# A change to a kernel

A Trainium2 kernel in Tile for eight cores. Each change is traced through the code before it is run; then its result is given, and at the end why.

## The inputs

From the reference program:

~~~python
D_MODEL = 2048
BATCH = 1
SEQ = 256
DEPTH = 1
CHUNK = 64
N_META = 16
D_MIX = D_MODEL
D_POOL = D_MIX // 2
POOL_WINDOWS = (2, 4, 8, 16)
N_POOL_GROUPS = len(POOL_WINDOWS)
POOL_GROUP = D_POOL // N_POOL_GROUPS
D_ATT = D_MIX - D_POOL
HEAD_DIM = 128
N_HEADS = D_ATT // HEAD_DIM
D_IN = D_POOL + 3 * D_ATT + N_HEADS
D_FF = ((8 * D_MODEL // 3 + 255) // 256) * 256
Q_BLOCK = 128
EPS = 1e-6
kernel_name = "hymba_pool_fox_macaron_block"
_drawn_inputs = setup_float32
def setup_float32(seed: int = 0) -> dict:
    key = jax.random.key(0)
    ks = jax.random.split(key, 20)
    f32 = jnp.float32
    def nrm(k, shape, s):
        return jax.random.normal(k, shape, f32) * s
    def gain(k, shape):
        return 1.0 + 0.05 * jax.random.normal(k, shape, f32)
    return {
        "x": jax.random.normal(ks[0], (BATCH, SEQ, D_MODEL), f32),
        "meta_tokens": nrm(ks[1], (N_META, D_MODEL), 1.0),
        "ffn1_norm": gain(ks[2], (DEPTH, D_MODEL)),
        "ffn1_w_gate": nrm(ks[3], (DEPTH, D_MODEL, D_FF), D_MODEL ** -0.5),
        "ffn1_w_up": nrm(ks[4], (DEPTH, D_MODEL, D_FF), D_MODEL ** -0.5),
        "ffn1_w_down": nrm(ks[5], (DEPTH, D_FF, D_MODEL), D_FF ** -0.5),
        "mix_norm": gain(ks[6], (DEPTH, D_MODEL)),
        "w_in": nrm(ks[7], (DEPTH, D_MODEL, D_IN), D_MODEL ** -0.5),
        "b_forget": jax.random.uniform(ks[8], (DEPTH, N_HEADS), f32, minval=1.0, maxval=5.0),
        "q_norm": gain(ks[9], (DEPTH, HEAD_DIM)),
        "k_norm": gain(ks[10], (DEPTH, HEAD_DIM)),
        "pool_w": nrm(ks[11], (DEPTH, N_POOL_GROUPS, POOL_GROUP, POOL_GROUP), POOL_GROUP ** -0.5),
        "pool_scale": 1.0 + 0.1 * jax.random.normal(ks[12], (DEPTH, D_POOL), f32),
        "w_out": nrm(ks[13], (DEPTH, D_MIX, D_MODEL), D_MIX ** -0.5),
        "ffn2_norm": gain(ks[14], (DEPTH, D_MODEL)),
        "ffn2_w_gate": nrm(ks[15], (DEPTH, D_MODEL, D_FF), D_MODEL ** -0.5),
        "ffn2_w_up": nrm(ks[16], (DEPTH, D_MODEL, D_FF), D_MODEL ** -0.5),
        "ffn2_w_down": nrm(ks[17], (DEPTH, D_FF, D_MODEL), D_FF ** -0.5),
    }
def setup_float32(seed=0):
    import zlib
    import numpy as np
    out = dict(_drawn_inputs(seed))
    spreads = {}
    factors = {'q_norm': 6.121, 'k_norm': 6.045, 'ffn2_norm': 3.357}
    for name, (base, spread) in spreads.items():
        noise = np.random.default_rng([zlib.crc32(name.encode()), seed]).standard_normal(out[name].shape)
        drawn = base * np.exp(spread * noise) if base else spread * noise
        out[name] = __import__('jax').numpy.asarray(drawn.astype(out[name].dtype))
    for name, factor in factors.items():
        out[name] = (out[name] * factor).astype(out[name].dtype)
    return out
def setup_inputs():
    return {k: jnp.asarray(v).astype(jnp.bfloat16) for k, v in setup_float32(0).items()}
~~~

## The kernel

This version passes the check below. Parts that the changes do not touch are left out, as marked.

~~~python
import ml_dtypes
import numpy as np
import concourse.bass as bass
import concourse.tile as tile
from concourse import masks, mybir
BF = mybir.dt.bfloat16
F32 = mybir.dt.float32
AF = mybir.ActivationFunctionType
OP = mybir.AluOpType
ET = mybir.EngineType
CORES = ("core_a", "core_b", "hbm")
GROUPS = [list(range(8))]
D = 2048
T = 272
NM = 16
S = 256
FF = 704
EPS = 1e-6
BIG = 1e30
KT = 16
HO = (0, 144)
HW = (144, 128)
LN_EXP = "natural_log_exp_and_others"
SILU = "silu_and_others"
def input_shard_spec():
    return {
        "ffn1_w_gate": (None, None, CORES),
        "ffn1_w_up": (None, None, CORES),
        "ffn1_w_down": (None, CORES, None),
        "ffn2_w_gate": (None, None, CORES),
        "ffn2_w_up": (None, None, CORES),
        "ffn2_w_down": (None, None, CORES),
        "w_out": (None, None, CORES),
    }
# ... lines 35 to 43 left out
    for core in range(8):
# ... lines 45 to 59 left out
def kernel(tc, ins, outs):
    nc = tc.nc
    with tc.manual_schedule(engines={ET.PE, ET.Activation, ET.DVE, ET.SP}):
        _body(tc, nc, ins, outs[0])
def _body(tc, nc, ins, out):
    pe, dve, act, pool, sp = nc.tensor, nc.vector, nc.scalar, nc.gpsimd, nc.sync
    pid = sp.partition_id()
# ... lines 67 to 70 left out
    SYNC = mybir.DependencyInfo(mybir.DependencyClass.Sync, mybir.DependencyReason.DATA)
    last = []
    def wload(o, i, after=None, depth=3, q=None):
        x = (q or sp).dma_start(out=o, in_=i)
        if depth and len(last) >= depth:
            tc.add_manual_dep(x.ins, last[-depth].ins.name, SYNC, reason="pace")
        if after is not None:
            tc.add_manual_dep(x.ins, after.ins.name, SYNC, reason="turn")
        last.append(x)
    def sload(o, i):
        sp.dma_start(out=o, in_=i)
# ... lines 82 to 86 left out
    ):
        xrow = sb.tile([128, 2, D], BF, name="xrow", tag="late")
        xmeta = sb.tile([16, D], BF, name="xmeta", tag="lateh")
        nrm = sb.tile([16, 128], BF, name="nrm")
        xv = ins["x"][0].rearrange("(b p) d -> p b d", p=128)
        def load_x(c, q=None):
            cs = slice(c * 512, c * 512 + 512)
            wload(xrow[:, :, cs], xv[:, :, cs], depth=0, q=q)
# ... lines 95 to 98 left out
        hidr = sb.tile([128, 40 * S], BF, name="hidr")
        warm = hidr[:, 0:512]
        dve.memset(warm, 0.0)
        ident = sb.tile([128, 128], BF, name="ident")
        masks.make_identity(nc, ident[:])
        ident = ident[:]
        ones = sb.tile([128, 128], BF, name="ones")
        dve.memset(ones[:], 1.0)
        onesf = sb.tile([128, 128], F32, name="onesf")
        dve.memset(onesf[:], 1.0)
        epst = sb.tile([128, 1], F32, name="epst")
        dve.memset(epst[:], EPS)
        eps2 = sb.tile([128, 1], F32, name="eps2")
        dve.memset(eps2[:], EPS * EPS)
        ssq = sb.tile([128, 11], F32, name="ssq")
        dve.memset(ssq[:], 0.0)
        wf = sb.tile([128, 2, 9], BF, name="wf")
        dve.memset(wf[:], 0.0)
        sq1 = sb.tile([128, 9], BF, name="sq1")
        dve.memset(sq1[:], 0.0)
        dve.memset(sq1[:, 8:9], 1.0)
        gu = {}
        def gu_tiles(n):
            gu[n] = [sb.tile([128, 4, 2 * FF], BF, name=f"{n}_gu{c}", tag=f"wgu{c}") for c in range(4)]
            g = ins[n + "_w_gate"][0].rearrange("(k p) f -> p k f", p=128)
            u = ins[n + "_w_up"][0].rearrange("(k p) f -> p k f", p=128)
            return g, u
        g1_, u1_ = gu_tiles("ffn1")
        def load_gu(n, gv, uv, c, grp, depth):
            t = gu[n][c]
            kd = slice(c * 4, c * 4 + 4)
            if grp == 0:
                wload(t[:, :, 320:FF], gv[:, kd, 320:FF], depth=depth)
                wload(t[:, :, FF + 320 :], uv[:, kd, 320:FF], depth=depth)
            else:
                wload(t[:, :, FF : FF + 320], uv[:, kd, 0:320], depth=depth)
                wload(t[:, :, 0:320], gv[:, kd, 0:320], depth=depth)
        load_x(1)
        for kk in (slice(0, 2), slice(2, 4)):
            wload(gu["ffn1"][0][:, kk, 320:FF], g1_[:, kk, 320:FF], depth=0)
            wload(gu["ffn1"][0][:, kk, FF + 320 :], u1_[:, kk, 320:FF], depth=0)
        load_x(2)
        load_x(3)
        load_gu("ffn1", g1_, u1_, 1, 0, 0)
        for c in range(2, 4):
            load_gu("ffn1", g1_, u1_, c, 0, 0)
        for c in range(2):
            load_gu("ffn1", g1_, u1_, c, 1, 0)
        xsl = sb.tile([128, 2, 256], BF, name="xsl")
        xslm = sb.tile([16, 256], BF, name="xslm")
        sload(xsl[:], ins["x"][0, :, bass.ds(pid * 256, 256)].rearrange("(b p) d -> p b d", p=128))
        sload(xslm[:], ins["meta_tokens"][:, bass.ds(pid * 256, 256)])
        sload(wf[:, :, 0:8], ins["w_in"][0, bass.ds(pid * 256, 256), 4096:4104].rearrange("(m p) f -> p m f", p=128))
        for c in range(2, 4):
            load_gu("ffn1", g1_, u1_, c, 1, 0)
        rows = sb.tile([16, 128], BF, name="rows")
# ... lines 155 to 160 left out
        wd1 = sb.tile([128, 5, D], BF, name="wd1", tag="wd1")
        wd1h = sb.tile([64, D], BF, name="wd1h", tag="wd1h")
        wd1v = ins["ffn1_w_down"][0]
        wload(wd1h[:], wd1v[640:704])
        for j in (3, 4, 0, 1, 2):
            wload(wd1[:, j], wd1v[j * 128 : j * 128 + 128])
        def dn_tiles(n, tag):
            return (
                sb.tile([128, 5, 8, 256], BF, name=tag, tag=tag),
                sb.tile([64, 8, 256], BF, name=tag + "h", tag=tag + "h"),
            )
        def load_dn(n, tiles):
            w = ins[n + "_w_down"][0].rearrange("(r f) c -> f r c", r=8)
            for j in range(5):
                wload(tiles[0][:, j], w[j * 128 : j * 128 + 128])
            wload(tiles[1][:], w[640:704])
        bfr = sb.tile([1, 1], BF, name="bfr")
        sload(bfr[:], ins["b_forget"][:, bass.ds(pid, 1)])
        selt = sb.tile([72, 384], F32, name="selt")
        sload(selt[:], d_sel[bass.ds(pid, 1), :, :].rearrange("o p t -> p (o t)"))
        maskt = sb.tile([128, 144 + T], BF, name="maskt")
        sload(maskt[:], d_mask[:, :])
        bandt = sb.tile([128, 4, 128], BF, name="bandt")
        sload(bandt[:], d_band[bass.ds(pid, 1), :, :, :].rearrange("o p b t -> p (o b) t"))
        def warmup(n):
            for _ in range(n):
                p = ps.tile([128, 512], F32, name="pwarm", tag="acc")
                pe.matmul(p[:], warm[:, 0:128], warm, start=True, stop=True)
        warmup(6)
        gT = sb.tile([128, 16], F32, name="gT")
        p0 = pt.tile([128, 16], BF, name="p0", tag="t")
        pe.transpose(p0[:], nrm[:], ident[0:16, 0:16])
        dve.tensor_copy(gT[:], p0[:])
        xT = sb.tile([128, KT, T], BF, name="xT", tag="xT")
        p0 = pt.tile([128, KT, 16], BF, name="pmeta", tag="t")
        for k in range(KT):
            pe.transpose(p0[:, k, :], xmeta[:, k * 128 : k * 128 + 128], ident[0:16, 0:16])
        dve.tensor_tensor(xT[:, :, 0:16], p0[:], gT[:].unsqueeze(2).to_broadcast([128, KT, 16]), op=OP.mult)
        def trans_chunk(c, fill=0):
            for k in range(c * 4, c * 4 + 4):
                trans(k, fill)
        def trans(k, fill=0):
            if True:
                ks = slice(k * 128, k * 128 + 128)
                p = pt.tile([128, S], BF, name="ptx", tag="t")
                pe.transpose(p[:, 0:128], xrow[:, 0, ks], ident)
                pe.transpose(p[:, 128:256], xrow[:, 1, ks], ident)
                warmup(fill)
                if k % 2 == 0:
                    dve.tensor_scalar(xT[:, k, 16:], p[:], gT[:, k : k + 1], None, op0=OP.mult)
                else:
                    act.activation(xT[:, k, 16:], p[:], AF.Copy, scale=gT[:, k : k + 1])
        def gcol(i):
            return 640 if i < 0 else i * 128
        def ucol(i):
            return 768 + i * 128
        colA = [gcol(3), gcol(4), ucol(2), ucol(3), ucol(4)]
        accA = []
        def mm_chunk(c, ks=range(4)):
            for k in (c * 4 + i for i in ks):
                for i, col in enumerate(colA):
                    pe.matmul(accA[i][:], gu["ffn1"][c][:, k - c * 4, col : col + 128], xT[:, k, :], start=k == 0, stop=k == KT - 1)
        junk = sb.tile([128, D], BF, name="junk", tag="wo")
        def xsq(b, q):
            cs = slice(q * 512, q * 512 + 512)
            i = 3 + b * 4 + q
            act.activation(junk[:, cs], xrow[:, b, cs], AF.Square, accum_out=ssq[:, i : i + 1])
        trans_chunk(0, 1)
        trans_chunk(1, 0)
        accA += [ps.tile([128, T], F32, name=f"accA{i}", tag="acc") for i in range(5)]
        junk2 = sb.tile([16, D], BF, name="junk2", tag="pw")
        for k in range(8):
            mm_chunk(k // 4, (k % 4,))
            trans(k + 8)
            if k % 2:
                xsq(0, k // 2)
                xsq(1, k // 2)
            if k == 1:
                dve.scalar_tensor_tensor(junk2[:], xmeta[:], 1.0, xmeta[:], op0=OP.mult, op1=OP.mult, accum_out=ssq[0:16, 0:1])
        dve.tensor_reduce(ssq[:, 1:3], ssq[:, 3:11].rearrange("p (b q) -> p b q", q=4), axis=mybir.AxisListType.X, op=OP.add)
        mm_chunk(2)
        act.activation(ssq[:, 0:3], ssq[:, 0:3], AF.Ln, scale=1.0 / D, bias=epst[:, 0:1])
        act.activation(ssq[:, 0:3], ssq[:, 0:3], AF.Exp, scale=-0.5)
        act.preload_act_table_set(SILU)
        mm_chunk(3, range(0, 1))
        rb1 = sb.tile([128, T], F32, name="rb1")
        prb = pt.tile([128, T], F32, name="prb", tag="t")
        for col, n_, idx in ((0, 16, 0), (16, 128, 1), (144, 128, 2)):
            dg = wk.tile([128, 128], F32, name="dg", tag=("z", "rr", "sc")[idx], bufs=1)
            dve.tensor_scalar(dg[0:n_, 0:n_], ident[0:n_, 0:n_], ssq[0:n_, idx : idx + 1], None, op0=OP.mult)
            pe.matmul(prb[:, col : col + n_], onesf[0:n_, :], dg[0:n_, 0:n_], start=True, stop=True)
        dve.tensor_copy(rb1[:], prb[:])
        mm_chunk(3, range(1, 4))
        lo, hi = slice(0, 64), slice(64, 128)
        def proj(n, col, rhs, W, ks=range(KT), p=None):
            if p is None:
                p = ps.tile([128, W], F32, name="pgu", tag="acc")
            for k in ks:
                pe.matmul(p[:], gu[n][k // 4][:, k % 4, col : col + 128], rhs(k), start=k == ks_first, stop=k == ks_last)
            return p
        ks_first, ks_last = 0, KT - 1
        def sw(cc, dst, src, sem):
            inc = cc.remote_dma_broadcast_einops(dst, src, remote_sem=sem, repeat="R p f -> S p R f")
            cc.wait_inc(sem, inc, acquire=[dst])
            return cc.last_trigger
        hid = hidr[:].rearrange("p (j r t) -> p j r t", j=5, r=8)
        def xchg(side, h, m):
            o = side * 4352 + (m * 1152 if h == 0 else 2304 + m * 1024)
            return hidr[:, o : o + 8 * HW[h]].rearrange("p (r t) -> p r t", r=8)
        hgA = sb.tile([128, 2, 8, 144], BF, name="hgA")
        hgB = sb.tile([128, 2, 8, 128], BF, name="hgB")
        hgh = (hgA, hgB)
        stA = sb.tile([72, 144], F32, name="stA")
        stB = sb.tile([72, 128], F32, name="stB")
        sth = (stA, stB)
        class Glu:
            def __init__(self, cc, rb, W, off, sems, nm):
                self.cc, self.rb, self.W, self.off, self.sems, self.nm = cc, rb, W, off, sems, nm
                self.g = {}
                self.u = {}
                self.trig = None
            def _u(self, i):
                if i not in self.u:
                    self.u[i] = wk.tile([128, self.W], BF, name=f"u{self.nm}", tag="u", bufs=7)
                return self.u[i]
            def gate(self, i, p):
                self.g[i] = wk.tile([128, self.W], BF, name=f"g{self.nm}", tag="g", bufs=4)
                dve.tensor_tensor(self.g[i][:], p[:], self.rb[:], op=OP.mult)
            def up(self, i, p):
                dve.tensor_tensor(self._u(i)[hi], p[lo], self.rb[lo], op=OP.mult)
                dve.tensor_tensor(self._u(i + 1)[lo], p[hi], self.rb[hi], op=OP.mult)
            def mixed(self, p):
                self.g[5] = wk.tile([128, self.W], BF, name=f"gh{self.nm}", tag="gh", bufs=2)
                dve.tensor_tensor(self.g[5][lo], p[lo], self.rb[lo], op=OP.mult)
                dve.tensor_tensor(self._u(0)[lo], p[hi], self.rb[hi], op=OP.mult)
            def make(self, i, o):
                n_ = 128 if i < 5 else 64
                s1 = wk.tile([128, self.W], BF, name="s1", tag="s1")
                act.activation(s1[0:n_], self.g[i][0:n_], AF.Silu)
                dve.tensor_tensor(o[0:n_], s1[0:n_], self.u[i][0:n_], op=OP.mult)
            def send(self, i):
                n_ = 128 if i < 5 else 64
                hm = wk.tile([128, self.W], BF, name="hm", tag="hm", bufs=3)
                self.make(i, hm)
                cs = slice(self.off, self.off + self.W)
                dst = hid[:, i, :, cs] if i < 5 else hidh[:, :, cs]
                self.trig = sw(self.cc, dst, hm[0:n_], self.sems[i])
        h0T = sb.tile([128, 2, T], BF, name="h0T")
        hgain = sb.tile([128, 2, T], F32, name="hgain")
        h1T = sb.tile([128, 2, T], F32, name="h1T")
        hgs = sb.tile([128, 2, T], BF, name="hgs")
        sqs = sb.tile([128, 2, T], BF, name="sqs")
        gc = sb.tile([128, 16], F32, name="gc")
        gqk = sb.tile([128, 1], F32, name="gqk")
        bcol = sb.tile([128, 1], F32, name="bcol")
        wi = sb.tile([128, 4, KT, 128], BF, name="wi", tag="late")
        wid = ins["w_in"][0].rearrange("(k p) f -> p k f", p=128)
        hm1 = sb.tile([128, 6, T], BF, name="hm1")
        with tc.collective(replica_groups=GROUPS, shared_outs=[hidr[:], hgA[:], hgB[:], stA[:], stB[:]], sems=12) as cc:
            sems = cc.sems
            x1 = lambda k: xT[:, k, :]
            G = Glu(cc, rb1, T, 0, None, "1")
# ... lines 323 to 328 left out
            G.make(4, hm1[:, 4, :])
            G.mixed(proj("ffn1", gcol(-1), x1, T))
            G.make(5, hm1[:, 5, :])
            G.up(0, proj("ffn1", ucol(0), x1, T))
            G.gate(0, proj("ffn1", gcol(0), x1, T))
            G.make(0, hm1[:, 0, :])
            for m in range(2):
                ms = slice(m * 128, m * 128 + 128)
                p = pt.tile([128, T], BF, name="ptx", tag="t")
# ... lines 338 to 347 left out
            pw = sb.tile([128, 4, 2, 256], BF, name="pw", tag="pw")
            wload(pw[:], ins["pool_w"][0].rearrange("g (m p) c -> p g m c", p=128))
            wo = sb.tile([128, KT, 256], BF, name="wo", tag="wo")
# ... lines 351 to 353 left out
            for c, col in enumerate((1024, 2048, 3072, 0)):
                for kk in range(2):
                    k8 = slice(kk * 8, kk * 8 + 8)
                    wload(wi[:, c, k8], wid[:, k8, bass.ds(pid * 128 + col, 128)])
            p = pt.tile([128, 16], BF, name="pgc", tag="t")
            pe.transpose(p[:], rows[:], ident[0:16, 0:16])
            dve.tensor_copy(gc[:], p[:])
            ghalf = sb.tile([128, 2], F32, name="ghalf")
# ... lines 362 to 365 left out
            p = pt.tile([128, 1], F32, name="pb", tag="t")
            pe.matmul(p[:], ones[0:1, :], bfr[0:1, 0:1], start=True, stop=True)
            dve.tensor_copy(bcol[:], p[:])
            def down1(h, m, mid=None):
                W = HW[h]
                cs = slice(HO[h], HO[h] + W)
                nb = 3 if h == 0 else 4
                banks = [ps.tile([128, nb, W], F32, name=f"pd{h}{m}", tag="acc") for _ in range(0, 8, nb)]
                snd = xchg(0, h, m)
                full = (3, 4, 0, 1, 2)
                def one(d, j):
                    o = banks[d // nb][:, d % nb, :]
                    col = slice(d * 256 + m * 128, d * 256 + m * 128 + 128)
                    final = d % nb == nb - 1 or d == 7
                    if j < 5:
                        pe.matmul(o, wd1[:, j, col], hm1[:, j, cs], start=False, stop=final and j == full[-1])
                    else:
                        pe.matmul(o, wd1h[:, col], hm1[0:64, 5, cs], start=d % nb == 0, stop=False)
                def evac(b):
                    lo_, hi_ = b * nb, min(8, b * nb + nb)
                    src = banks[b][:, 0 : hi_ - lo_, :]
                    if b == 1:
                        act.copy(snd[:, lo_:hi_], src)
                    else:
                        dve.tensor_copy(snd[:, lo_:hi_], src)
                for d in range(8):
                    one(d, 5)
                if (h, m) == (0, 0):
                    for part in (full[0:4], full[4:]):
                        for d in range(8):
                            for j in part:
                                one(d, j)
                    for b in range(len(banks)):
                        evac(b)
                else:
                    for b in range(len(banks)):
                        for d in range(b * nb, min(8, b * nb + nb)):
                            for j in full:
                                one(d, j)
                        evac(b)
                        if b == 0 and mid is not None:
                            mid()
                sem = sems[2 * h + m]
                dst = xchg(1, h, m)
                inc = cc.remote_dma_broadcast_einops(dst, snd, remote_sem=sem, rearrange="R p S w -> S p R w")
                cc.wait_inc(sem, inc, acquire=[dst])
            def sum1(h, m):
                p = pt.tile([128, HW[h]], F32, name="psum1", tag="t")
                rcv = xchg(1, h, m)
                for r in range(8):
                    pe.matmul(p[:], ident, rcv[:, r, :], start=r == 0, stop=r == 7)
                return fin1(h, m, p)
            def fin1(h, m, p):
                cs = slice(HO[h], HO[h] + HW[h])
                dve.scalar_tensor_tensor(hgs[:, m, cs], p[:], ghalf[:, m : m + 1], hgain[:, m, cs], op0=OP.mult, op1=OP.add)
                tg = sw(cc, hgh[h][:, m], hgs[:, m, cs], sems[6 + 3 * h + m])
                dve.scalar_tensor_tensor(h1T[:, m, cs], p[:], 0.5, h0T[:, m, cs], op0=OP.mult, op1=OP.add)
                act.activation(sqs[:, m, cs], h1T[:, m, cs], AF.Square)
                dve.tensor_scalar(hgain[:, m, cs], h1T[:, m, cs], gc[:, 2 + m : 3 + m], None, op0=OP.mult)
                return tg
            def stat1(h):
                cs = slice(HO[h], HO[h] + HW[h])
                p = pt.tile([9, HW[h]], F32, name="pst", tag="t")
                for m in range(2):
                    pe.matmul(p[:], wf[:, m, :], hgs[:, m, cs], start=m == 0, stop=False)
                for m in range(2):
                    pe.matmul(p[:], sq1[:], sqs[:, m, cs], start=False, stop=m == 1)
                sts = wk.tile([9, HW[h]], F32, name="sts", tag="sts")
                act.copy(sts[:], p[:])
                inc = cc.remote_dma_broadcast_einops(sth[h][:], sts[:], remote_sem=sems[8 + 3 * h], repeat="R p f -> S (R p) f")
                cc.wait_inc(sems[8 + 3 * h], inc, acquire=[sth[h][:]])
                return cc.last_trigger
            pwT = sb.tile([128, 4, 2, 256], BF, name="pwT")
            def fold1():
                for b in range(2):
                    p = pt.tile([128, 2, 2, 256], BF, name="ppw", tag="t")
                    for g in range(2):
                        for dd in range(2):
                            for m in range(2):
                                pe.transpose(p[:, g, dd, m * 128 : m * 128 + 128], pw[:, 2 * b + g, m, dd * 128 : dd * 128 + 128], ident)
                    dve.tensor_tensor(
                        pwT[:, 2 * b : 2 * b + 2].rearrange("p g d c -> p (g d) c"), p[:].rearrange("p g d c -> p (g d) c"),
                        gc[:, 8 + 4 * b : 12 + 4 * b].unsqueeze(2).to_broadcast([128, 4, 256]), op=OP.mult,
                    )
            def fold2(g):
                p = ps.tile([128, 2, 256], F32, name="pfold", tag="acc")
                for m in range(2):
                    for dd in range(2):
                        pe.matmul(p[:, m, :], pwT[:, g, dd, m * 128 : m * 128 + 128], wo[:, 2 * g + dd, :], start=dd == 0, stop=dd == 1)
                act.copy(wo[:, 2 * g : 2 * g + 2, :], p[:])
            down1(0, 0)
            down1(0, 1)
            sum1(0, 0)
            down1(1, 0)
            fold1()
            sum1(0, 1)
            down1(1, 1, lambda: stat1(0))
            g2_, u2_ = gu_tiles("ffn2")
            def load_gu2(grp, depth, after=None):
                for c in range(4):
                    t = gu["ffn2"][c]
                    for h in range(2):
                        k2 = slice(h * 2, h * 2 + 2)
                        kd = slice(c * 4 + h * 2, c * 4 + h * 2 + 2)
                        if grp == 0:
                            wload(t[:, k2, 320:FF], g2_[:, kd, 320:FF], after, depth)
                            after = None
                            wload(t[:, k2, FF + 320 :], u2_[:, kd, 320:FF], depth=depth)
                        else:
                            wload(t[:, k2, FF : FF + 320], u2_[:, kd, 0:320], after, depth)
                            after = None
                            wload(t[:, k2, 0:320], g2_[:, kd, 0:320], depth=depth)
            zz = {}
            rb2 = {}
            kn = sb.tile([128, T], F32, name="kn")
            cum = sb.tile([128, T], F32, name="cum")
            vp = sb.tile([128, 3, 2, 128], BF, name="vp")
            ex = sb.tile([128, 64, 128], BF, name="ex", tag="wd1")
            mixr = ex[:, 0:32].rearrange("p (h c r) f -> p h c r f", h=2, c=2)
            h2g = ex[:, 32:64].rearrange("p (h m r) f -> p h m r f", h=2, m=2)
            st2 = sb.tile([8, 2, 128], F32, name="st2")
            def win(h, m, cs):
                if not zz:
                    pass
                for c in cs:
                    if (h, c // 2) not in zz:
                        zz[h, c // 2] = ps.tile([128, 2, HW[h]], F32, name=f"pz{h}{c}", tag="acc")
                    p = zz[h, c // 2]
                    for r in range(8):
                        pe.matmul(
                            p[:, c % 2, :], wi[:, c, 2 * r + m, :], hgh[h][:, m, r, :],
                            start=m == 0 and c % 2 == 0 and r == 0, stop=m == 1 and c % 2 == 1 and r == 7,
                        )
            def stats(h):
                W = HW[h]
                p = pt.tile([128, 2, W], F32, name="psel", tag="t")
                pe.matmul(p[:, 0, :], selt[:, 0:128], sth[h][:], start=True, stop=True)
                pe.matmul(p[:, 1, :], selt[:, 128:256], sth[h][:], start=True, stop=True)
                rb = sb.tile([128, W], F32, name=f"rb2{h}")
                act.activation(rb[:], p[:, 0, :], AF.Ln, scale=1.0 / D, bias=epst[:, 0:1])
                act.activation(rb[:], rb[:], AF.Exp, scale=-0.5)
                rb2[h] = rb
                fl = wk.tile([128, W], F32, name="fl", tag="fl", bufs=1)
                dve.tensor_tensor(fl[:], p[:, 1, :], rb[:], op=OP.mult)
                return fl
            def forget(h, fl):
                W = HW[h]
                cs = slice(HO[h], HO[h] + W)
                fa = wk.tile([128, W], F32, name="fa", tag="fa", bufs=1)
                act.activation(fa[:], fl[:], AF.Abs, bias=bcol[:, 0:1])
                act.activation(fa[:], fa[:], AF.Exp, scale=-1.0)
                act.activation(fa[:], fa[:], AF.Ln, bias=1.0)
                mn = wk.tile([128, W], F32, name="mn", tag="mn", bufs=1)
                dve.tensor_scalar(mn[:], fl[:], bcol[:, 0:1], 0.0, op0=OP.add, op1=OP.min)
                return mn, fa
            def forget2(h, mn, fa):
                W = HW[h]
                cs = slice(HO[h], HO[h] + W)
                dve.tensor_tensor(mn[:], mn[:], fa[:], op=OP.subtract)
                init = 0.0 if h == 0 else cum[:, 143:144]
                dve.tensor_tensor_scan(cum[:, cs], onesf[:, 0:1].to_broadcast([128, W]), mn[:], init, op0=OP.mult, op1=OP.add)
                nk = 144 if h == 0 else T
                mk = maskt[:, 0:144] if h == 0 else maskt[:, 144:]
                bias = sb.tile([128, nk], F32, name=f"bias{h}")
                dve.tensor_tensor(bias[:], cum[:, 0:nk], mk, op=OP.add)
                return bias
            def norm1(h):
                zs = wk.tile([128, 2, HW[h]], BF, name="zs", tag="zs")
                act.activation(zs[:], zz[h, 0][:], AF.Square)
                return zs
            def norm2(h, zs):
                W = HW[h]
                p = pt.tile([128, 2, W], F32, name="pn", tag="t")
                pe.matmul(p[:], selt[:, 256:384], sth[h][:].unsqueeze(1).to_broadcast([72, 2, W]), start=True, stop=False)
                pe.matmul(p[:], ones[:], zs[:], start=False, stop=True)
                rr = wk.tile([128, 2, W], F32, name="rr", tag="rr", bufs=1)
# ... lines 542 to 545 left out
                qn = sb.tile([128, 128], F32, name=f"qn{h}")
# ... lines 547 to 549 left out
            def vp1(h):
                W = HW[h]
                t = wk.tile([128, 2, W], BF, name="vpT", tag="vpT")
                dve.tensor_tensor(t[:], zz[h, 1][:], rb2[h][:].unsqueeze(1).to_broadcast([128, 2, W]), op=OP.mult)
                return t
            def vp2(h, t):
                p = pt.tile([128, 4, 128], BF, name="pvt", tag="t")
                for c in range(2):
                    pe.transpose(p[:, c, :], t[:, c, 0:128], ident)
                    if h == 0:
                        pe.transpose(p[0:16, 2 + c, :], t[:, c, 128:144], ident)
                act.copy(vp[:, 2 * h], p[:, 0:2])
                if h == 0:
                    act.copy(vp[0:16, 1], p[0:16, 2:4])
            def pooled(h):
                p = pt.tile([128, 128], F32, name="ppool", tag="t")
                if h == 0:
                    pe.matmul(p[:], vp[:, 0, 1, :], bandt[:, 0], start=True, stop=False)
                    pe.matmul(p[:], vp[0:16, 1, 1, :], bandt[0:16, 1], start=False, stop=True)
                else:
                    pe.matmul(p[:], vp[0:16, 1, 1, :], bandt[0:16, 2], start=True, stop=False)
                    pe.matmul(p[:], vp[:, 2, 1, :], bandt[:, 3], start=False, stop=True)
                po = wk.tile([128, 128], BF, name="pooled", tag="pooled")
                act.copy(po[:], p[:])
                sw(cc2, mixr[:, h, 0], po[:], s2[h])
            def score(h, qn, bias):
                nk = 144 if h == 0 else T
                p = pt.tile([128, nk], F32, name="pscore", tag="t")
                pe.matmul(p[:], qn[:], kn[:, 0:nk], start=True, stop=True)
                sc = wk.tile([128, T], F32, name="sc", tag="sc", bufs=1)
                mx = wk.tile([128, 1], F32, name="mx", tag="mx")
                dve.tensor_tensor_reduce(sc[:, 0:nk], p[:], bias[:], 1.0, 3e38, op0=OP.add, op1=OP.min, accum_out=mx[:])
                pr = wk.tile([128, T], F32, name="pr", tag="pr", bufs=1)
                sm = wk.tile([128, 1], F32, name="sm", tag="sm")
                act.activation(pr[:, 0:nk], sc[:, 0:nk], AF.Exp, bias=mx[:, 0:1], scale=-1.0, accum_out=sm[:, 0:1])
                dve.reciprocal(sm[:], sm[:])
                pb_ = wk.tile([128, T], BF, name="prb", tag="prb")
                dve.tensor_scalar(pb_[:, 0:nk], pr[:, 0:nk], sm[:, 0:1], None, op0=OP.mult)
                return pb_
            def probT(h, pb_):
                p = pt.tile([128, 3, 128], BF, name="ppt", tag="t")
                t = wk.tile([128, 3, 128], BF, name="prT", tag="prT")
                pe.transpose(p[:, 0, :], pb_[:, 0:128], ident)
                if h == 1:
                    pe.transpose(p[:, 1, :], pb_[:, 144:272], ident)
                pe.transpose(p[0:16, 2, :], pb_[:, 128:144], ident)
                dve.tensor_copy(t[:, 0 : 1 + h], p[:, 0 : 1 + h])
                act.copy(t[0:16, 2], p[0:16, 2])
                return t
            def attend(h, t):
                p = pt.tile([128, 128], F32, name="po", tag="t")
                pe.matmul(p[:], vp[:, 0, 0, :], t[:, 0], start=True, stop=False)
                if h == 1:
                    pe.matmul(p[:], vp[:, 2, 0, :], t[:, 1], start=False, stop=False)
                pe.matmul(p[:], vp[0:16, 1, 0, :], t[0:16, 2], start=False, stop=True)
                at = wk.tile([128, 128], BF, name="att", tag="att")
                dve.tensor_copy(at[:], p[:])
                return sw(cc2, mixr[:, h, 1], at[:], s2[2 + h])
            win(0, 0, range(4))
            sum1(1, 0)
            tgB = sum1(1, 1)
# ... lines 611 to 614 left out
            stat1(1)
            load_gu2(0, 3, tgB)
        hidh = sb.tile([64, 8, S], BF, name="hidh", tag="wd1h")
        fin = sb.tile([128, 2, 8, 256], BF, name="fin", tag="xT")
        with tc.collective(replica_groups=GROUPS, shared_outs=[ex[:], st2[:], hidr[:], hidh[:], fin[:]], sems=24) as cc2:
            s2, s3, cc3 = cc2.sems[0:10], cc2.sems[10:24], cc2
            h2T = sb.tile([128, 2, S], F32, name="h2T")
            h2s = sb.tile([128, 2, S], BF, name="h2s")
            sq2 = sb.tile([128, 2, S], BF, name="sq2")
            ph = {}
            rb3 = {}
            def wout(h, m, part):
                if part == 0:
                    ph[h, m] = ps.tile([128, 128], F32, name=f"ph{h}{m}", tag="acc")
                p = ph[h, m]
                for k in range(8):
                    src = mixr[:, h, part, k, :]
                    pe.matmul(p[:], wo[:, part * 8 + k, m * 128 : m * 128 + 128], src, start=part == 0 and k == 0, stop=part == 1 and k == 7)
            def fin2(h, m):
                cs = slice(h * 128, h * 128 + 128)
                c1 = slice(NM + h * 128, NM + h * 128 + 128)
                dve.scalar_tensor_tensor(h2s[:, m, cs], ph[h, m][:], gc[:, 2 + m : 3 + m], hgain[:, m, c1], op0=OP.mult, op1=OP.add)
                sw(cc2, h2g[:, h, m], h2s[:, m, cs], s2[4 + 3 * h + m])
                dve.tensor_tensor(h2T[:, m, cs], ph[h, m][:], h1T[:, m, c1], op=OP.add)
                act.activation(sq2[:, m, cs], h2T[:, m, cs], AF.Square)
            def stat2(h):
                cs = slice(h * 128, h * 128 + 128)
                p = pt.tile([1, 128], F32, name="pst2", tag="t")
                for m in range(2):
                    pe.matmul(p[:], ones[:, 0:1], sq2[:, m, cs], start=m == 0, stop=m == 1)
                sts = wk.tile([1, 128], F32, name="sts2", tag="sts2")
                act.copy(sts[:], p[:])
                inc = cc2.remote_dma_broadcast_einops(st2[:, h], sts[:], remote_sem=s2[6 + 3 * h], repeat="R p f -> S (R p) f")
                cc2.wait_inc(s2[6 + 3 * h], inc, acquire=[st2[:, h]])
            def rstd3(h):
                rb = sb.tile([128, 128], F32, name=f"rb3{h}")
                p = pt.tile([128, 128], F32, name="prs2", tag="t")
                pe.matmul(p[:], onesf[0:8, :], st2[:, h], start=True, stop=True)
                act.activation(rb[:], p[:], AF.Ln, scale=1.0 / D, bias=epst[:, 0:1])
                act.activation(rb[:], rb[:], AF.Exp, scale=-0.5)
                rb3[h] = rb
# ... lines 656 to 659 left out
            def ffn2a(h, part):
                if h not in acc2:
                    b0 = ps.tile([128, 4, 128], F32, name="pgu", tag="acc")
                    b1 = ps.tile([128, 128], F32, name="pgu", tag="acc")
                    acc2[h] = [b0[:, i, :] for i in range(4)] + [b1[:]]
                for k in part:
                    for i, (kind, t) in enumerate(cols2):
                        col = gcol(t) if kind == "g" else ucol(t)
                        pe.matmul(
                            acc2[h][i], gu["ffn2"][k // 4][:, k % 4, col : col + 128], h2g[:, h, k % 2, k // 2, :],
                            start=k == order[0] and i in (0, 4), stop=k == order[-1] and i in (3, 4),
                        )
            GL = {}
            def ffn2b(h):
                GL[h] = G = Glu(cc3, rb3[h], 128, h * 128, s3[6 * h : 6 * h + 6], "2")
                for p, (kind, i) in zip(acc2[h], cols2):
                    (G.gate if kind == "g" else G.up)(i, p)
                    if kind == "u" and i > 2:
                        G.send(i)
# ... lines 679 to 723 left out
            identf = sb.tile([128, 128], F32, name="identf")
            dve.tensor_copy(identf[:], ident)
            h2n = sb.tile([128, 2, 256], F32, name="h2n")
            def resid(h):
                p = pt.tile([128, 256], F32, name="ph2", tag="t")
                for m in range(2):
                    pe.transpose(p[:, m * 128 : m * 128 + 128], h2T[:, m, h * 128 : h * 128 + 128], identf[:])
                act.copy(h2n[:, h, :], p[:])
# ... lines 732 to 737 left out
            for h in range(2):
                xs = lambda k: h2g[:, h, k % 2, k // 2, :]
                G = GL[h]
# ... lines 741 to 747 left out
                resid(h)
            def down2(h, js, p):
                bs = slice(h * 128, h * 128 + 128)
                for j in js:
                    for r in range(8):
                        if j < 5:
                            pe.matmul(p[:], hid[:, j, r, bs], wd2[0][:, j, r, :], start=j == 3 and r == 0, stop=j == 2 and r == 7)
                        else:
                            pe.matmul(p[:], hidh[:, r, bs], wd2[1][:, r, :], start=False, stop=False)
            for h in range(2):
                p = ps.tile([128, 256], F32, name="pd2", tag="acc")
                down2(h, (3, 4, 5, 0, 1, 2), p)
                fo = wk.tile([128, 256], BF, name="fo", tag="fo")
                dve.scalar_tensor_tensor(fo[:], p[:], 0.5, h2n[:, h, :], op0=OP.mult, op1=OP.add)
                sw(cc3, fin[:, h], fo[:], s3[12 + h])
                sp.dma_start(out=out[0, h * 128 : h * 128 + 128, :], in_=fin[:, h].rearrange("p r f -> p (r f)"))
~~~

## The check

Each version is built for the chip and then run in the instruction-level simulator with its race detector on. The run must end, and the outputs must be finite and agree with the reference within bounds. A version can fail by a data race, a semaphore race, a deadlock, NaN or inf, wrong values, a read of memory that it has not written, or a refusal by the build. The simulator fills memory that was never written with NaN and refuses most reads of bytes that still belong to an earlier tile. Tile gives a tile its slot at its first write; tiles of one tag take their slots in the order in which the code first writes them, while other ready work may be reordered; a deadlock over slots is found when the kernel is built.

## Change 1, to the kernel above

~~~diff
--- before.py
+++ after.py
@@ -110,7 +110,7 @@
         dve.memset(epst[:], EPS)
         eps2 = sb.tile([128, 1], F32, name="eps2")
         dve.memset(eps2[:], EPS * EPS)
-        ssq = sb.tile([128, 11], F32, name="ssq")
+        ssq = sb.tile([128, 15], F32, name="ssq")
         dve.memset(ssq[:], 0.0)
         wf = sb.tile([128, 2, 9], BF, name="wf")
         dve.memset(wf[:], 0.0)
@@ -124,33 +124,28 @@
             u = ins[n + "_w_up"][0].rearrange("(k p) f -> p k f", p=128)
             return g, u
         g1_, u1_ = gu_tiles("ffn1")
-        def load_gu(n, gv, uv, c, grp, depth):
-            t = gu[n][c]
+        load_x(1)
+        for c in range(4):
+            for kk in (slice(0, 2), slice(2, 4)):
+                kd = slice(c * 4 + kk.start, c * 4 + kk.stop)
+                wload(gu["ffn1"][c][:, kk, 320:FF], g1_[:, kd, 320:FF], depth=0)
+                wload(gu["ffn1"][c][:, kk, FF + 320 :], u1_[:, kd, 320:FF], depth=0)
+            if c < 2:
+                load_x(c + 2)
+        for c in range(4):
             kd = slice(c * 4, c * 4 + 4)
-            if grp == 0:
-                wload(t[:, :, 320:FF], gv[:, kd, 320:FF], depth=depth)
-                wload(t[:, :, FF + 320 :], uv[:, kd, 320:FF], depth=depth)
-            else:
-                wload(t[:, :, FF : FF + 320], uv[:, kd, 0:320], depth=depth)
-                wload(t[:, :, 0:320], gv[:, kd, 0:320], depth=depth)
-        load_x(1)
-        for kk in (slice(0, 2), slice(2, 4)):
-            wload(gu["ffn1"][0][:, kk, 320:FF], g1_[:, kk, 320:FF], depth=0)
-            wload(gu["ffn1"][0][:, kk, FF + 320 :], u1_[:, kk, 320:FF], depth=0)
-        load_x(2)
-        load_x(3)
-        load_gu("ffn1", g1_, u1_, 1, 0, 0)
-        for c in range(2, 4):
-            load_gu("ffn1", g1_, u1_, c, 0, 0)
+            wload(gu["ffn1"][c][:, :, FF : FF + 320], u1_[:, kd, 0:320], depth=0)
         for c in range(2):
-            load_gu("ffn1", g1_, u1_, c, 1, 0)
+            kd = slice(c * 4, c * 4 + 4)
+            wload(gu["ffn1"][c][:, :, 0:320], g1_[:, kd, 0:320], depth=0)
         xsl = sb.tile([128, 2, 256], BF, name="xsl")
         xslm = sb.tile([16, 256], BF, name="xslm")
         sload(xsl[:], ins["x"][0, :, bass.ds(pid * 256, 256)].rearrange("(b p) d -> p b d", p=128))
         sload(xslm[:], ins["meta_tokens"][:, bass.ds(pid * 256, 256)])
         sload(wf[:, :, 0:8], ins["w_in"][0, bass.ds(pid * 256, 256), 4096:4104].rearrange("(m p) f -> p m f", p=128))
         for c in range(2, 4):
-            load_gu("ffn1", g1_, u1_, c, 1, 0)
+            kd = slice(c * 4, c * 4 + 4)
+            wload(gu["ffn1"][c][:, :, 0:320], g1_[:, kd, 0:320], depth=0)
         rows = sb.tile([16, 128], BF, name="rows")
         dve.memset(rows[:], 0.0)
         sload(rows[0:2, :], ins["mix_norm"][0, bass.ds(pid * 256, 256)].rearrange("(m p) -> m p", p=128))
@@ -159,21 +154,24 @@
         sload(rows[5:6, :], ins["k_norm"][:, :])
         sload(rows[8:16, :], ins["pool_scale"][0].rearrange("(k p) -> k p", p=128))
         wd1 = sb.tile([128, 5, D], BF, name="wd1", tag="wd1")
-        wd1h = sb.tile([64, D], BF, name="wd1h", tag="wd1h")
+        wd1h = sb.tile([128, 1280], BF, name="wd1h", tag="wd1h")
         wd1v = ins["ffn1_w_down"][0]
-        wload(wd1h[:], wd1v[640:704])
+        wload(wd1h[0:64, 0:768], wd1v[640:704, 0:768])
+        wload(wd1h[64:128, 0:768], wd1v[640:704, 768:1536])
+        wload(wd1h[0:64, 768:1280], wd1v[640:704, 1536:2048])
         for j in (3, 4, 0, 1, 2):
             wload(wd1[:, j], wd1v[j * 128 : j * 128 + 128])
         def dn_tiles(n, tag):
             return (
                 sb.tile([128, 5, 8, 256], BF, name=tag, tag=tag),
-                sb.tile([64, 8, 256], BF, name=tag + "h", tag=tag + "h"),
+                sb.tile([128, 4, 256], BF, name=tag + "h", tag=tag + "h"),
             )
         def load_dn(n, tiles):
             w = ins[n + "_w_down"][0].rearrange("(r f) c -> f r c", r=8)
             for j in range(5):
                 wload(tiles[0][:, j], w[j * 128 : j * 128 + 128])
-            wload(tiles[1][:], w[640:704])
+            wload(tiles[1][0:64], w[640:704, 0:4])
+            wload(tiles[1][64:128], w[640:704, 4:8])
         bfr = sb.tile([1, 1], BF, name="bfr")
         sload(bfr[:], ins["b_forget"][:, bass.ds(pid, 1)])
         selt = sb.tile([72, 384], F32, name="selt")
@@ -223,26 +221,31 @@
         junk = sb.tile([128, D], BF, name="junk", tag="wo")
         def xsq(b, q):
             cs = slice(q * 512, q * 512 + 512)
-            i = 3 + b * 4 + q
+            i = 7 + b * 4 + q
             act.activation(junk[:, cs], xrow[:, b, cs], AF.Square, accum_out=ssq[:, i : i + 1])
+        junk2 = sb.tile([16, D], BF, name="junk2", tag="pw")
+        def msq(q):
+            cs = slice(q * 512, q * 512 + 512)
+            dve.scalar_tensor_tensor(junk2[:, cs], xmeta[:, cs], 1.0, xmeta[:, cs], op0=OP.mult, op1=OP.mult, accum_out=ssq[0:16, 3 + q : 4 + q])
         trans_chunk(0, 1)
-        trans_chunk(1, 0)
         accA += [ps.tile([128, T], F32, name=f"accA{i}", tag="acc") for i in range(5)]
-        junk2 = sb.tile([16, D], BF, name="junk2", tag="pw")
-        for k in range(8):
+        for k in range(14):
             mm_chunk(k // 4, (k % 4,))
-            trans(k + 8)
-            if k % 2:
-                xsq(0, k // 2)
-                xsq(1, k // 2)
-            if k == 1:
-                dve.scalar_tensor_tensor(junk2[:], xmeta[:], 1.0, xmeta[:], op0=OP.mult, op1=OP.mult, accum_out=ssq[0:16, 0:1])
-        dve.tensor_reduce(ssq[:, 1:3], ssq[:, 3:11].rearrange("p (b q) -> p b q", q=4), axis=mybir.AxisListType.X, op=OP.add)
-        mm_chunk(2)
+            if k < 12:
+                trans(k + 4)
+            if k % 4 == 3:
+                q = k // 4
+                xsq(0, q)
+                xsq(1, q)
+                msq(q)
+                if q == 2:
+                    xsq(0, 3)
+                    xsq(1, 3)
+                    msq(3)
+        dve.tensor_reduce(ssq[:, 0:3], ssq[:, 3:15].rearrange("p (b q) -> p b q", q=4), axis=mybir.AxisListType.X, op=OP.add)
         act.activation(ssq[:, 0:3], ssq[:, 0:3], AF.Ln, scale=1.0 / D, bias=epst[:, 0:1])
         act.activation(ssq[:, 0:3], ssq[:, 0:3], AF.Exp, scale=-0.5)
         act.preload_act_table_set(SILU)
-        mm_chunk(3, range(0, 1))
         rb1 = sb.tile([128, T], F32, name="rb1")
         prb = pt.tile([128, T], F32, name="prb", tag="t")
         for col, n_, idx in ((0, 16, 0), (16, 128, 1), (144, 128, 2)):
@@ -250,7 +253,7 @@
             dve.tensor_scalar(dg[0:n_, 0:n_], ident[0:n_, 0:n_], ssq[0:n_, idx : idx + 1], None, op0=OP.mult)
             pe.matmul(prb[:, col : col + n_], onesf[0:n_, :], dg[0:n_, 0:n_], start=True, stop=True)
         dve.tensor_copy(rb1[:], prb[:])
-        mm_chunk(3, range(1, 4))
+        mm_chunk(3, range(2, 4))
         lo, hi = slice(0, 64), slice(64, 128)
         def proj(n, col, rhs, W, ks=range(KT), p=None):
             if p is None:
@@ -278,7 +281,7 @@
                 self.cc, self.rb, self.W, self.off, self.sems, self.nm = cc, rb, W, off, sems, nm
                 self.g = {}
                 self.u = {}
-                self.trig = None
+                self.inc = 0
             def _u(self, i):
                 if i not in self.u:
                     self.u[i] = wk.tile([128, self.W], BF, name=f"u{self.nm}", tag="u", bufs=7)
@@ -303,8 +306,12 @@
                 hm = wk.tile([128, self.W], BF, name="hm", tag="hm", bufs=3)
                 self.make(i, hm)
                 cs = slice(self.off, self.off + self.W)
-                dst = hid[:, i, :, cs] if i < 5 else hidh[:, :, cs]
-                self.trig = sw(self.cc, dst, hm[0:n_], self.sems[i])
+                dst = hid[:, i, :, cs] if i < 5 else hidh[0:64, :, cs]
+                self.inc += self.cc.remote_dma_broadcast_einops(dst, hm[0:n_], remote_sem=self.sems, repeat="R p f -> S p R f")
+            def arrive(self):
+                cs = slice(self.off, self.off + self.W)
+                self.cc.wait_inc(self.sems, self.inc, acquire=[hid[:, :, :, cs], hidh[0:64, :, cs]])
+                dve.tensor_copy(hidh[hi, 0:4, cs], hidh[lo, 4:8, cs])
         h0T = sb.tile([128, 2, T], BF, name="h0T")
         hgain = sb.tile([128, 2, T], F32, name="hgain")
         h1T = sb.tile([128, 2, T], F32, name="h1T")
@@ -329,6 +336,7 @@
             G.make(4, hm1[:, 4, :])
             G.mixed(proj("ffn1", gcol(-1), x1, T))
             G.make(5, hm1[:, 5, :])
+            dve.tensor_copy(hm1[hi, 5, :], hm1[lo, 5, :])
             G.up(0, proj("ffn1", ucol(0), x1, T))
             G.gate(0, proj("ffn1", gcol(0), x1, T))
             G.make(0, hm1[:, 0, :])
@@ -354,7 +362,7 @@
             for c, col in enumerate((1024, 2048, 3072, 0)):
                 for kk in range(2):
                     k8 = slice(kk * 8, kk * 8 + 8)
-                    wload(wi[:, c, k8], wid[:, k8, bass.ds(pid * 128 + col, 128)])
+                    wload(wi[:, c, k8], wid[:, k8, bass.ds(pid * 128 + col, 128)], depth=2)
             p = pt.tile([128, 16], BF, name="pgc", tag="t")
             pe.transpose(p[:], rows[:], ident[0:16, 0:16])
             dve.tensor_copy(gc[:], p[:])
@@ -369,7 +377,7 @@
             def down1(h, m, mid=None):
                 W = HW[h]
                 cs = slice(HO[h], HO[h] + W)
-                nb = 3 if h == 0 else 4
+                nb = 3
                 banks = [ps.tile([128, nb, W], F32, name=f"pd{h}{m}", tag="acc") for _ in range(0, 8, nb)]
                 snd = xchg(0, h, m)
                 full = (3, 4, 0, 1, 2)
@@ -380,7 +388,10 @@
                     if j < 5:
                         pe.matmul(o, wd1[:, j, col], hm1[:, j, cs], start=False, stop=final and j == full[-1])
                     else:
-                        pe.matmul(o, wd1h[:, col], hm1[0:64, 5, cs], start=d % nb == 0, stop=False)
+                        side = hi if d // 3 == 1 else lo
+                        c0 = (d % 3 + 3 * (d // 6)) * 256 + m * 128
+                        pe.matmul(o, wd1h[side, c0 : c0 + 128], hm1[side, 5, cs], start=firsts[d // nb], stop=False)
+                        firsts[d // nb] = False
                 def evac(b):
                     lo_, hi_ = b * nb, min(8, b * nb + nb)
                     src = banks[b][:, 0 : hi_ - lo_, :]
@@ -388,7 +399,8 @@
                         act.copy(snd[:, lo_:hi_], src)
                     else:
                         dve.tensor_copy(snd[:, lo_:hi_], src)
-                for d in range(8):
+                firsts = [True] * len(banks)
+                for d in (0, 3, 1, 4, 2, 5, 6, 7):
                     one(d, 5)
                 if (h, m) == (0, 0):
                     for part in (full[0:4], full[4:]):
@@ -409,11 +421,15 @@
                 dst = xchg(1, h, m)
                 inc = cc.remote_dma_broadcast_einops(dst, snd, remote_sem=sem, rearrange="R p S w -> S p R w")
                 cc.wait_inc(sem, inc, acquire=[dst])
-            def sum1(h, m):
-                p = pt.tile([128, HW[h]], F32, name="psum1", tag="t")
+            def sum1(h, m, on_pe):
                 rcv = xchg(1, h, m)
-                for r in range(8):
-                    pe.matmul(p[:], ident, rcv[:, r, :], start=r == 0, stop=r == 7)
+                if on_pe:
+                    p = pt.tile([128, HW[h]], F32, name="psum1", tag="t")
+                    for r in range(8):
+                        pe.matmul(p[:], ident, rcv[:, r, :], start=r == 0, stop=r == 7)
+                else:
+                    p = wk.tile([128, HW[h]], F32, name="dsum1", tag="dsum", bufs=1)
+                    dve.tensor_reduce(p[:], rcv.rearrange("p r t -> p t r"), axis=mybir.AxisListType.X, op=OP.add)
                 return fin1(h, m, p)
             def fin1(h, m, p):
                 cs = slice(HO[h], HO[h] + HW[h])
@@ -455,10 +471,10 @@
                 act.copy(wo[:, 2 * g : 2 * g + 2, :], p[:])
             down1(0, 0)
             down1(0, 1)
-            sum1(0, 0)
+            sum1(0, 0, False)
             down1(1, 0)
             fold1()
-            sum1(0, 1)
+            sum1(0, 1, False)
             down1(1, 1, lambda: stat1(0))
             g2_, u2_ = gu_tiles("ffn2")
             def load_gu2(grp, depth, after=None):
@@ -606,18 +622,18 @@
                 dve.tensor_copy(at[:], p[:])
                 return sw(cc2, mixr[:, h, 1], at[:], s2[2 + h])
             win(0, 0, range(4))
-            sum1(1, 0)
-            tgB = sum1(1, 1)
+            sum1(1, 0, False)
+            tgB = sum1(1, 1, True)
             win(0, 1, (0, 1))
             zsA = norm1(0)
             flA = stats(0)
             win(0, 1, (2, 3))
             stat1(1)
             load_gu2(0, 3, tgB)
-        hidh = sb.tile([64, 8, S], BF, name="hidh", tag="wd1h")
+        hidh = sb.tile([128, 8, S], BF, name="hidh", tag="wd1h")
         fin = sb.tile([128, 2, 8, 256], BF, name="fin", tag="xT")
-        with tc.collective(replica_groups=GROUPS, shared_outs=[ex[:], st2[:], hidr[:], hidh[:], fin[:]], sems=24) as cc2:
-            s2, s3, cc3 = cc2.sems[0:10], cc2.sems[10:24], cc2
+        with tc.collective(replica_groups=GROUPS, shared_outs=[ex[:], st2[:], hidr[:], hidh[0:64], fin[:]], sems=14) as cc2:
+            s2, s3, cc3 = cc2.sems[0:10], cc2.sems[10:14], cc2
             h2T = sb.tile([128, 2, S], F32, name="h2T")
             h2s = sb.tile([128, 2, S], BF, name="h2s")
             sq2 = sb.tile([128, 2, S], BF, name="sq2")
@@ -671,7 +687,7 @@
                         )
             GL = {}
             def ffn2b(h):
-                GL[h] = G = Glu(cc3, rb3[h], 128, h * 128, s3[6 * h : 6 * h + 6], "2")
+                GL[h] = G = Glu(cc3, rb3[h], 128, h * 128, s3[h], "2")
                 for p, (kind, i) in zip(acc2[h], cols2):
                     (G.gate if kind == "g" else G.up)(i, p)
                     if kind == "u" and i > 2:
@@ -745,19 +761,24 @@
                         G.up(i, proj("ffn2", ucol(i), xs, 128, order))
                     G.gate(i, proj("ffn2", gcol(i), xs, 128, order))
                     G.send(i)
+                    if h == 1 and i == 1:
+                        GL[0].arrive()
                 resid(h)
+            GL[1].arrive()
             def down2(h, js, p):
                 bs = slice(h * 128, h * 128 + 128)
                 for j in js:
                     for r in range(8):
+                        if j == 5 and r > 3:
+                            continue
                         if j < 5:
-                            pe.matmul(p[:], hid[:, j, r, bs], wd2[0][:, j, r, :], start=j == 3 and r == 0, stop=j == 2 and r == 7)
+                            pe.matmul(p[:], hid[:, j, r, bs], wd2[0][:, j, r, :], start=j == 3 and r == 0, stop=False)
                         else:
-                            pe.matmul(p[:], hidh[:, r, bs], wd2[1][:, r, :], start=False, stop=False)
+                            pe.matmul(p[:], hidh[:, r, bs], wd2[1][:, r, :], start=False, stop=r == 3)
             for h in range(2):
                 p = ps.tile([128, 256], F32, name="pd2", tag="acc")
-                down2(h, (3, 4, 5, 0, 1, 2), p)
+                down2(h, (3, 4, 0, 1, 2, 5), p)
                 fo = wk.tile([128, 256], BF, name="fo", tag="fo")
                 dve.scalar_tensor_tensor(fo[:], p[:], 0.5, h2n[:, h, :], op0=OP.mult, op1=OP.add)
-                sw(cc3, fin[:, h], fo[:], s3[12 + h])
+                sw(cc3, fin[:, h], fo[:], s3[2 + h])
                 sp.dma_start(out=out[0, h * 128 : h * 128 + 128, :], in_=fin[:, h].rearrange("p r f -> p (r f)"))
~~~

### Trace

1. Hunks in order.
 a. `ssq` grows from 11 to 15 F32 columns.
 b. `load_gu` is removed and the ffn1 gate/up loads are written out: column ranges 320:FF, FF+320:, FF:FF+320, 0:320.
 c. `wd1h` becomes [128,1280] with three loads. `dn_tiles` gives the tail tile as [128,4,256], loaded in two halves.
 d. New `msq(q)` (columns 3..6). `xsq` uses 7..14. The loop now runs k = 0..13, and the reduce covers three statistics.
 e. `mm_chunk(3, range(2, 4))` closes accA.
 f. `Glu`: one semaphore, summed `inc`, new `arrive()` with a DVE copy into `hidh[hi]`.
 g. `hm1[hi, 5]` is copied from `hm1[lo, 5]`. The `wi` loads use depth 2.
 h. `down1`: nb = 3 always, row halves for j = 5, `firsts`.
 i. `sum1(h, m, on_pe)`: a DVE reduce into tag `dsum` for three of the four calls.
 j. `hidh` [128,8,256], shared only in 0:64. Semaphores go from 24 to 14.
 k. `arrive` calls, and `down2` order (3,4,0,1,2,5) with j = 5 over r = 0..3.

2. Weight loads. For c = 0, kk = 0:2 and 2:4 fetch rows kd = 0:2 and 2:4. For c = 3, kd = 12:14 and 14:16. Gate 320:FF lands in columns 320:704, up 320:FF in 1024:1408, up 0:320 in 704:1024, gate 0:320 in 0:320. All 1408 columns of each of the four tiles are filled, c = 2 and 3 receiving gate 0:320 after the small loads. Does any x chunk go missing? `load_x(1)` is first, then 2 after c = 0 and 3 after c = 1. Chunk 0 is loaded outside these hunks, as the diff leaves it. Nothing is lost.

3. Statistics. Does any column carry two sums? For b = 0, q = 0..3 gives 7..10, and b = 1 gives 11..14. `msq` gives 3..6 on rows 0:16, the other rows staying zero from `dve.memset(ssq[:], 0.0)`. `ssq[:, 3:15]` as (b q) with q = 4 gives b = 3: meta, block 0, block 1, into columns 0, 1, 2. These are the idx values 0, 1, 2 read by `dg`. At k = 3, 7, 11 q is 0, 1, 2, and q = 3 is done at k = 11. At k = 13, 13 % 4 = 1, so nothing repeats. The Ln on unused rows of column 0 sees EPS, which is finite.

4. accA. `trans_chunk(0, 1)` writes xT 0..3. Trip k = 0 multiplies xT[0], then transposes 4. Trip 7 multiplies 7, then transposes 11. Trip 11 multiplies 11, then transposes 15. Trips 12 and 13 only multiply. The final call covers 14 and 15, with stop at 15. Sixteen terms, each written before it is read. The warmups stay in front of the five accA tiles, as `fill` is 0 in the loop, so no `acc` tile is requested while they are held.

5. `wd1h`. Low half columns 0:768 hold d = 0,1,2, high half 0:768 holds d = 3,4,5, low 768:1280 holds d = 6,7. `c0` for m = 0: d = 2 gives 512, d = 3 gives 0, d = 5 gives 512, d = 6 gives (0+3)*256 = 768, d = 7 gives 1024. With m = 1, d = 7 ends at 1280, the tile's edge. The side rule `d // 3 == 1` picks 3,4,5. High columns 768:1280 are never written and never read. The activation on rows 64:128 comes from `dve.tensor_copy(hm1[hi, 5, :], hm1[lo, 5, :])`, after `make(5)` wrote rows 0:64. It has a single input, so the Trainium skill's held/hang clause on two inputs does not arise.

6. Can the two row tiles meet in one bank? The Trainium skill (PSUM) warns that TensorE writes from different row tiles of one tiling mode into one bank × quadrant collide. Order 0,3,1,4,2,5,6,7 gives banks 0,1,0,1,0,1,2,2 and sides lo,hi,lo,hi,lo,hi,lo,lo. Bank 0 sees only lo, bank 1 only hi, bank 2 only lo. The following j = 3 matmuls use all 128 rows, which is another tiling mode than that of the 64-row halves, so they do not meet either half as a second row tile of one mode. This is also why nb had to become 3 for h = 1: with 4, d = 3 (hi) would share bank 0 with lo.

7. Flags and banks. `firsts` is set before the first `one`. Starts fall on d = 0, 3, 6, each the first write to its bank. d = 1 finds cleared bits and overwrites, then j = 3 adds. `stop` is on d = 2, 5, 7 with j = 2. For h = 1 three tiles of 3*128*4 = 1536 bytes fit a bank each. The pool already gave three tiles to h = 0 and five to accA, and each `down1` evacuates all of its own, so no slot cycle forms. `evac` for h = 1 covers 0:3, 3:6, 6:8, eight blocks in all.

8. DVE `sum1`. `rcv` [128,8,W] viewed as p t r, reduced over X, gives [128,W] in F32 from BF16, so accumulation is not low precision. Later dims only step inside a partition. `fin1` then reads `p` and `hgain`, both SBUF and both starting at partition 0. `dsum` has one slot: its last reader is the h1T line, before the next reduce in DVE program order. Could DVE block a peer? `sum1(0,0)` waits for data sent by every core's `down1(0,0)`, which precedes it everywhere; the old `fin1` waited there too. `tgB` still comes from the PE variant through `fin1`.

9. Single semaphore in `Glu`. Could a partial count release a reader? Sends 0..5 of half h all raise `s3[h]`, and `self.inc` adds every returned amount. The only wait is for the full total, so no subset meets it. `s3` has 4 entries: 0,1 for hid, 2,3 for fin. `s2` uses 0,1,2,3, then 4,5,6 and 7,8,9. No index repeats, and 14 matches. The first `Glu` gets None and never sends.

10. Placement of `arrive`. The h = 0 trips and `ffn2b(0)` are complete when h = 1 reaches i = 1, so GL[0].inc holds all its sends. The loop header is left out, but tile 1 has to be sent inside a loop like this. No core needs what a peer sends behind its `arrive` to finish h = 0, so the DVE wait cannot close a cycle. GL[1].arrive() follows the loop. The acquire lists cover all j of hid and rows 0:64 of hidh for the half's columns; remote traffic for h = 1 goes to columns 128:256 while the h = 0 copy touches 0:128.

11. `down2`. Low row r of hidh holds rank r, and high row r holds rank r+4 from `hidh[lo, 4:8]`. `tiles[1][0:64]` holds ranks 0..3 and `[64:128]` ranks 4..7. The products match, K = 128. Only r = 0..3 is read, so unwritten high rows 4..7 stay untouched. Start is at j = 3, r = 0; stop at j = 5, r = 3, now the last matmul.

12. Space. hidh stays at 4096 bytes per partition, the new tail tile is half its old size, and dsum adds 576 bytes. The whole total cannot be formed. Uses of `load_gu` or `trig` in left-out lines cannot be ruled out; no printed line uses them.

13. Weighing. No printed line yields a fault. The riskiest new access is the PE read of `hidh[64:128, 0:4]`, closed by `dve.tensor_copy(hidh[hi, 0:4, cs], hidh[lo, 4:8, cs])` behind a wait for the full total. Next is the row-tile packing in `down1`, closed by the bank assignment in step 6. The forecast is that the version passes.

Verdict before the run: it passes the check (chance of passing: 80 in 100).

### Result

The version passed the check.

## Why change 1 passed

A near version failed with a data race:

~~~text
concourse.bass_interp.WorkerRaceCondition: Worker process crashed during simulation: 1 (exit code 1), 2 (exit code 1), 3 (exit code 1), 4 (exit code 1), 5 (exit code 1), 6 (exit code 1), 7 (exit code 1), 8 (exit code 1)
[cut]
~~~

From that version to this one:

~~~diff
--- before.py
+++ after.py
@@ -155,8 +155,9 @@
         sload(rows[8:16, :], ins["pool_scale"][0].rearrange("(k p) -> k p", p=128))
         wd1 = sb.tile([128, 5, D], BF, name="wd1", tag="wd1")
-        wd1h = sb.tile([128, D // 2], BF, name="wd1h", tag="wd1h")
+        wd1h = sb.tile([128, 1280], BF, name="wd1h", tag="wd1h")
         wd1v = ins["ffn1_w_down"][0]
-        wload(wd1h[0:64], wd1v[640:704, 0 : D // 2])
-        wload(wd1h[64:128], wd1v[640:704, D // 2 :])
+        wload(wd1h[0:64, 0:768], wd1v[640:704, 0:768])
+        wload(wd1h[64:128, 0:768], wd1v[640:704, 768:1536])
+        wload(wd1h[0:64, 768:1280], wd1v[640:704, 1536:2048])
         for j in (3, 4, 0, 1, 2):
             wload(wd1[:, j], wd1v[j * 128 : j * 128 + 128])
@@ -377,5 +378,5 @@
                 W = HW[h]
                 cs = slice(HO[h], HO[h] + W)
-                nb = 3 if h == 0 else 4
+                nb = 3
                 banks = [ps.tile([128, nb, W], F32, name=f"pd{h}{m}", tag="acc") for _ in range(0, 8, nb)]
                 snd = xchg(0, h, m)
@@ -388,6 +389,6 @@
                         pe.matmul(o, wd1[:, j, col], hm1[:, j, cs], start=False, stop=final and j == full[-1])
                     else:
-                        side = lo if d < 4 else hi
-                        c0 = (d % 4) * 256 + m * 128
+                        side = hi if d // 3 == 1 else lo
+                        c0 = (d % 3 + 3 * (d // 6)) * 256 + m * 128
                         pe.matmul(o, wd1h[side, c0 : c0 + 128], hm1[side, 5, cs], start=firsts[d // nb], stop=False)
                         firsts[d // nb] = False
@@ -400,5 +401,5 @@
                         dve.tensor_copy(snd[:, lo_:hi_], src)
                 firsts = [True] * len(banks)
-                for d in (0, 4, 1, 5, 2, 6, 3, 7):
+                for d in (0, 3, 1, 4, 2, 5, 6, 7):
                     one(d, 5)
                 if (h, m) == (0, 0):
~~~

The fragile place is the K = 64 tail product in `down1`. `wd1h[side, ...]` with `hm1[side, 5, cs]` runs in the row tile of partitions 0:64 or of 64:128.

The deciding rule comes from the Trainium skill's PSUM page: TensorE writes from different row tiles may not reach one PSUM bank at the same time, and software must order them. Its bits and columns being disjoint does not help.

In this version `side = hi if d // 3 == 1 else lo` with `nb = 3` gives bank 0 (d = 0,1,2) only lo, bank 1 (3,4,5) only hi and bank 2 (6,7) only lo. The alternation 0,3,1,4,2,5 therefore switches bank with each switch of side.

The near version used `side = lo if d < 4 else hi`. For h = 0, where nb was 3, bank 1 took d = 4 and 5 from hi and d = 3 from lo, in the order 4, 5, 3. For h = 1, with nb = 4, the banks were already pure: 0..3 lo, 4..7 hi.

The message reports `WorkerRaceCondition` on all eight workers and is cut before any pair, so the likely pair is d = 3 against d = 5 (or 4) in bank 1 of the h = 0 calls. The `wd1h` layout, `nb` and the order follow from the new grouping. The near version on a chip is not run; the skill page measured error 1004 for such writes at four or more fp32 columns.

The trace in hindsight. The forecast was right. Step 6 decided it: it recounted banks 0,1,0,1,0,1,2,2 against sides lo,hi,lo,hi,lo,hi,lo,lo and saw why `nb` had to become 3 beside the new side rule. Step 10 rested on a left-out loop header ("tile 1 has to be sent inside a loop like this"), and step 12 left open unseen uses of `load_gu` and `trig` and the space total. The pass settles these for the build and the simulator: the version built, and `GL[0].arrive()` met its count.

To carry over. When matmuls with K = 64 are split over two partition halves to overlap, list for every loop shape which half writes each PSUM bank. For writes to one quadrant that software does not order, the grouping by half must agree with the grouping by bank, even where the columns are disjoint.
